# Moving the second block's layer-norm scale and bias for row-half 1 from ScalarE and GpSimd to VectorE, with the semaphores that go with it

A Trainium2 kernel in raw Bass, reviewed for correctness before it was run.

## The reference

~~~python
import jax, jax.numpy as jnp
from jax import lax
import numpy as np
import math
D_MODEL = 2048
BATCH = 1
SEQ = 256
DEPTH = 1
ROPE_THETA = 500000.0
NORM_EPS = 1e-6
BLOCK = 128
MAX_POS_OFFSET = 1024
MLA_HEADS = D_MODEL // 128
MLA_NOPE = 128
MLA_ROPE = 64
MLA_V = 128
MLA_QK = MLA_NOPE + MLA_ROPE
MLA_KV_RANK = D_MODEL // 4
MLA_WIDTH = MLA_HEADS * MLA_V
DIL_GROUPS = ((128, 1), (512, 4), (2048, 16))
DIL_N_GROUPS = 3
DIL_HEADS = D_MODEL // 256
DIL_HEAD_DIM = 128
DIL_ROT = DIL_HEAD_DIM // 4
DIL_WIDTH = DIL_HEADS * DIL_HEAD_DIM
DIL_QKV = 3 * DIL_N_GROUPS * DIL_WIDTH
IN_SIZES = (MLA_HEADS * MLA_QK, MLA_KV_RANK + MLA_ROPE, MLA_WIDTH, DIL_QKV, DIL_WIDTH, D_MODEL, D_MODEL)
IN_SPLITS = (3072, 3648, 5696, 14912, 15936, 17984)
IN_TOTAL = 20032
def rms_norm(x, g):
    xf = x.astype(jnp.float32)
    y = xf * lax.rsqrt(jnp.mean(jnp.square(xf), axis=-1, keepdims=True) + NORM_EPS)
    return (y * g.astype(jnp.float32)).astype(x.dtype)
def rotary(x, positions):
    r = x.shape[-1]
    inv_freq = 1.0 / (ROPE_THETA ** (jnp.arange(0, r, 2, dtype=jnp.float32) / r))
    ang = positions.astype(jnp.float32)[:, :, None, None] * inv_freq
    cos, sin = jnp.cos(ang), jnp.sin(ang)
    xf = x.astype(jnp.float32)
    x1, x2 = xf[..., : r // 2], xf[..., r // 2:]
    return jnp.concatenate([x1 * cos - x2 * sin, x2 * cos + x1 * sin], axis=-1).astype(x.dtype)
def partial_rotary(x, positions):
    return jnp.concatenate([rotary(x[..., :DIL_ROT], positions), x[..., DIL_ROT:]], axis=-1)
def causal_dense_attention(q, k, v):
    B, S, H, Dk = q.shape
    n_blk = S // BLOCK
    scale = Dk ** -0.5
    qb = jnp.moveaxis(q.reshape(B, n_blk, BLOCK, H, Dk), 1, 0)
    k_pos = jnp.arange(S)
    def one_block(args):
        q_blk, blk = args
        s = jnp.einsum('bqhd,bkhd->bhqk', q_blk, k, preferred_element_type=jnp.float32) * scale
        q_pos = blk * BLOCK + jnp.arange(BLOCK)
        s = jnp.where(k_pos[None, :] <= q_pos[:, None], s, -jnp.inf)
        p = jax.nn.softmax(s, axis=-1)
        return jnp.einsum('bhqk,bkhd->bqhd', p.astype(v.dtype), v)
    out = lax.map(one_block, (qb, jnp.arange(n_blk)))
    return jnp.moveaxis(out, 0, 1).reshape(B, S, H, v.shape[-1])
def dilated_group_attention(q, k, v, window, dilation):
    B, S, H, D = q.shape
    n_steps = window // dilation
    span = dilation * BLOCK
    s_pad = -(-S // span) * span
    n_blk = s_pad // span
    def to_blocks(t):
        t = jnp.pad(t, ((0, 0), (0, s_pad - S), (0, 0), (0, 0)))
        t = jnp.swapaxes(t.reshape(B, s_pad // dilation, dilation, H, D), 1, 2)
        return t.reshape(B, dilation, n_blk, BLOCK, H, D)
    def with_prev(t):
        prev = jnp.pad(t[:, :, :-1], ((0, 0), (0, 0), (1, 0), (0, 0), (0, 0), (0, 0)))
        return jnp.concatenate([prev, t], axis=3)
    qb = to_blocks(q)
    kb = with_prev(to_blocks(k))
    vb = with_prev(to_blocks(v))
    s = jnp.einsum('brnqhd,brnkhd->brnhqk', qb, kb, preferred_element_type=jnp.float32) * (D ** -0.5)
    q_idx = BLOCK + jnp.arange(BLOCK)[:, None]
    k_idx = jnp.arange(2 * BLOCK)[None, :]
    rel = q_idx - k_idx
    band = (rel >= 0) & (rel <= n_steps)
    has_prev = (jnp.arange(n_blk) > 0)[:, None, None] | (k_idx >= BLOCK)[None]
    valid = band[None] & has_prev
    s = jnp.where(valid[None, None, :, None], s, -jnp.inf)
    m = jnp.max(s, axis=-1, keepdims=True)
    e = jnp.exp(s - m)
    l = jnp.sum(e, axis=-1, keepdims=True)
    o = jnp.einsum('brnhqk,brnkhd->brnqhd', (e / l).astype(v.dtype), vb)
    lse = jnp.swapaxes((m + jnp.log(l))[..., 0], 3, 4)
    def from_blocks(t):
        t = t.reshape((B, dilation, s_pad // dilation) + t.shape[4:])
        t = jnp.swapaxes(t, 1, 2)
        return t.reshape((B, s_pad) + t.shape[3:])[:, :S]
    return from_blocks(o), from_blocks(lse)
def mla_branch(q_all, kv_a, positions, g_kv, w_kv_b):
    B, S, _ = q_all.shape
    q = q_all.reshape(B, S, MLA_HEADS, MLA_QK)
    q = jnp.concatenate([q[..., :MLA_NOPE], rotary(q[..., MLA_NOPE:], positions)], axis=-1)
    c_kv = rms_norm(kv_a[..., :MLA_KV_RANK], g_kv)
    k_pe = rotary(kv_a[..., MLA_KV_RANK:][:, :, None, :], positions)
    kv = jnp.einsum('bsr,rhe->bshe', c_kv, w_kv_b.reshape(MLA_KV_RANK, MLA_HEADS, MLA_NOPE + MLA_V))
    k = jnp.concatenate([kv[..., :MLA_NOPE], jnp.broadcast_to(k_pe, (B, S, MLA_HEADS, MLA_ROPE))], axis=-1)
    v = kv[..., MLA_NOPE:]
    return causal_dense_attention(q, k, v).reshape(B, S, MLA_WIDTH)
def dilated_branch(qkv, positions):
    B, S, _ = qkv.shape
    qkv = qkv.reshape(B, S, 3, DIL_N_GROUPS * DIL_HEADS, DIL_HEAD_DIM)
    q = partial_rotary(qkv[:, :, 0], positions).reshape(B, S, DIL_N_GROUPS, DIL_HEADS, DIL_HEAD_DIM)
    k = partial_rotary(qkv[:, :, 1], positions).reshape(B, S, DIL_N_GROUPS, DIL_HEADS, DIL_HEAD_DIM)
    v = qkv[:, :, 2].reshape(B, S, DIL_N_GROUPS, DIL_HEADS, DIL_HEAD_DIM)
    outs, lses = [], []
    for g, (window, dilation) in enumerate(DIL_GROUPS):
        o, lse = dilated_group_attention(q[:, :, g], k[:, :, g], v[:, :, g], window, dilation)
        outs.append(o)
        lses.append(lse)
    wts = jax.nn.softmax(jnp.stack(lses, axis=0), axis=0)
    o = jnp.sum(wts[..., None] * jnp.stack(outs, axis=0).astype(jnp.float32), axis=0)
    return o.astype(qkv.dtype).reshape(B, S, DIL_WIDTH)
def first_inputs(seed: int = 0) -> dict:
    key = jax.random.key(seed)
    ks = jax.random.split(key, 16)
    def nrm(k, shape, fan_in):
        return jax.random.normal(k, shape, jnp.float32) * (fan_in ** -0.5)
    x = jax.random.normal(ks[0], (BATCH, SEQ, D_MODEL), jnp.float32)
    c = jax.random.normal(ks[1], (BATCH, D_MODEL), jnp.float32)
    offset = jax.random.randint(ks[2], (BATCH, 1), 0, MAX_POS_OFFSET, dtype=jnp.int32)
    positions = jnp.arange(SEQ, dtype=jnp.int32)[None, :] + offset
    w_ada = nrm(ks[3], (DEPTH, D_MODEL, 3 * D_MODEL), D_MODEL)
    b_ada = 0.02 * jax.random.normal(ks[4], (DEPTH, 3 * D_MODEL), jnp.float32)
    g_pre = 1.0 + 0.02 * jax.random.normal(ks[5], (DEPTH, D_MODEL), jnp.float32)
    g_post = 1.0 + 0.02 * jax.random.normal(ks[6], (DEPTH, D_MODEL), jnp.float32)
    w_in = nrm(ks[7], (DEPTH, D_MODEL, IN_TOTAL), D_MODEL)
    g_kv = 1.0 + 0.02 * jax.random.normal(ks[8], (DEPTH, MLA_KV_RANK), jnp.float32)
    w_kv_b = nrm(ks[9], (DEPTH, MLA_KV_RANK, MLA_HEADS * (MLA_NOPE + MLA_V)), MLA_KV_RANK)
    w_mla_proj = nrm(ks[10], (DEPTH, MLA_WIDTH, D_MODEL), MLA_WIDTH)
    w_dil_proj = nrm(ks[11], (DEPTH, DIL_WIDTH, D_MODEL), DIL_WIDTH)
    w_o = nrm(ks[12], (DEPTH, D_MODEL, D_MODEL), D_MODEL)
    return {'x': x, 'c': c, 'positions': positions, 'w_ada': w_ada, 'b_ada': b_ada,
            'g_pre': g_pre, 'g_post': g_post, 'w_in': w_in, 'g_kv': g_kv, 'w_kv_b': w_kv_b,
            'w_mla_proj': w_mla_proj, 'w_dil_proj': w_dil_proj, 'w_o': w_o}
def first_block(x, c, positions, w_ada, b_ada, g_pre, g_post, w_in, g_kv, w_kv_b,
              w_mla_proj, w_dil_proj, w_o):
    for layer in range(DEPTH):
        mod = jnp.einsum('bd,de->be', jax.nn.silu(c), w_ada[layer]) + b_ada[layer]
        shift, scale, gate = jnp.split(mod, 3, axis=-1)
        h = rms_norm(x, g_pre[layer]) * (1.0 + scale[:, None, :]) + shift[:, None, :]
        proj = jnp.einsum('bsd,de->bse', h, w_in[layer])
        q_mla, kv_a, z_mla, qkv_dil, z_dil, gl_mla, gl_dil = jnp.split(proj, IN_SPLITS, axis=-1)
        a = mla_branch(q_mla, kv_a, positions, g_kv[layer], w_kv_b[layer]) * jax.nn.silu(z_mla)
        y_mla = jnp.einsum('bse,ed->bsd', a, w_mla_proj[layer])
        bb = dilated_branch(qkv_dil, positions) * jax.nn.silu(z_dil)
        y_dil = jnp.einsum('bse,ed->bsd', bb, w_dil_proj[layer])
        merged = jax.nn.sigmoid(gl_mla) * y_mla + jax.nn.sigmoid(gl_dil) * y_dil
        out = jnp.einsum('bsd,de->bse', merged, w_o[layer])
        x = x + gate[:, None, :] * rms_norm(out, g_post[layer])
    return x
DEPTH_2 = 2
N_A_LAYERS = DEPTH_2 // 2
N_B_LAYERS = DEPTH_2 - N_A_LAYERS
HEAD_DIM = 128
N_HEADS = D_MODEL // HEAD_DIM
N_KV_A = 4
GROUP_A = N_HEADS // N_KV_A
IDX_HEADS = 16
IDX_DIM = 64
INDEX_TOPK = 256
PLE_DIM = 256
ROPE_THETA_2 = 10000.0
A_BLOCK = 64
B_BLOCK = 128
LN_EPS = 1e-5
DN_ALPHA = (2 * DEPTH_2) ** 0.25
DN_BETA = (8 * DEPTH_2) ** -0.25
ATTN_W = N_HEADS * HEAD_DIM
KV_W_A = N_KV_A * HEAD_DIM
A_SPLITS = (ATTN_W, KV_W_A, KV_W_A, ATTN_W, IDX_HEADS * IDX_DIM, IDX_HEADS, IDX_DIM)
A_IN_WIDTH = sum(A_SPLITS)
NEG_BIG = -1e30
def _split(h, sizes):
    idx, acc = [], 0
    for s in sizes[:-1]:
        acc += s
        idx.append(acc)
    return jnp.split(h, idx, axis=-1)
def _layer_norm(x, g, b):
    xf = x.astype(jnp.float32)
    mu = jnp.mean(xf, axis=-1, keepdims=True)
    var = jnp.mean(jnp.square(xf - mu), axis=-1, keepdims=True)
    y = (xf - mu) * lax.rsqrt(var + LN_EPS) * g.astype(jnp.float32) + b.astype(jnp.float32)
    return y.astype(x.dtype)
def _rope(x, pos):
    half = x.shape[-1] // 2
    inv = ROPE_THETA_2 ** (-jnp.arange(half, dtype=jnp.float32) / half)
    ang = pos.astype(jnp.float32)[..., None] * inv
    cos = jnp.cos(ang)[:, :, None, :]
    sin = jnp.sin(ang)[:, :, None, :]
    xf = x.astype(jnp.float32)
    x1, x2 = xf[..., :half], xf[..., half:]
    return jnp.concatenate([x1 * cos - x2 * sin, x2 * cos + x1 * sin], axis=-1).astype(x.dtype)
def _to_blocks(a, blk):
    b, s = a.shape[0], a.shape[1]
    return a.reshape(b, s // blk, blk, *a.shape[2:]).swapaxes(0, 1)
def _dsa_mixer(x, pos, w_in, w_out):
    B, S, _ = x.shape
    h = x @ w_in
    q, k, v, g, qi, wi, ki = _split(h, A_SPLITS)
    q = _rope(q.reshape(B, S, N_HEADS, HEAD_DIM), pos)
    k = _rope(k.reshape(B, S, N_KV_A, HEAD_DIM), pos)
    v = v.reshape(B, S, N_KV_A, HEAD_DIM)
    qi = _rope(qi.reshape(B, S, IDX_HEADS, IDX_DIM), pos)
    ki = _rope(ki.reshape(B, S, 1, IDX_DIM), pos)[:, :, 0]
    wi = wi.astype(jnp.float32) * (IDX_HEADS ** -0.5 * IDX_DIM ** -0.5)
    k_top = min(INDEX_TOPK, S // 4)
    n_blk = S // A_BLOCK
    key_pos = jnp.arange(S)
    scale = HEAD_DIM ** -0.5
    def block(args):
        i, qb, qib, wib = args
        t = i * A_BLOCK + jnp.arange(A_BLOCK)
        dots = jnp.einsum('bqhd,bsd->bqhs', qib, ki, preferred_element_type=jnp.float32)
        score = jnp.einsum('bqhs,bqh->bqs', jax.nn.relu(dots), wib)
        causal = key_pos[None, :] <= t[:, None]
        score = jnp.where(causal[None], score, NEG_BIG)
        _, sel = lax.top_k(score, k_top)
        valid = sel <= t[None, :, None]
        ks = jax.vmap(lambda kb, ib: kb[ib])(k, sel)
        vs = jax.vmap(lambda vb, ib: vb[ib])(v, sel)
        qg = qb.reshape(B, A_BLOCK, N_KV_A, GROUP_A, HEAD_DIM)
        s = jnp.einsum('bqgrd,bqkgd->bqgrk', qg, ks, preferred_element_type=jnp.float32) * scale
        s = jnp.where(valid[:, :, None, None, :], s, -jnp.inf)
        pr = jax.nn.softmax(s, axis=-1).astype(vs.dtype)
        o = jnp.einsum('bqgrk,bqkgd->bqgrd', pr, vs)
        return o.reshape(B, A_BLOCK, ATTN_W)
    o = lax.map(block, (jnp.arange(n_blk), _to_blocks(q, A_BLOCK),
                        _to_blocks(qi, A_BLOCK), _to_blocks(wi, A_BLOCK)))
    o = o.swapaxes(0, 1).reshape(B, S, ATTN_W)
    return (o * jax.nn.silu(g)) @ w_out
def _stick_breaking_mixer(x, k, v, w_q, w_out):
    B, S, _ = x.shape
    q, g = _split(x @ w_q, (ATTN_W, ATTN_W))
    q = q.reshape(B, S, N_HEADS, HEAD_DIM)
    n_blk = S // B_BLOCK
    key_pos = jnp.arange(S)
    scale = HEAD_DIM ** -0.5
    def block(args):
        i, qb = args
        t = i * B_BLOCK + jnp.arange(B_BLOCK)
        z = jnp.einsum('bqhd,bshd->bhqs', qb, k, preferred_element_type=jnp.float32) * scale
        strict = (key_pos[None, :] < t[:, None])[None, None]
        log_keep = jnp.where(strict, jax.nn.log_sigmoid(-z), 0.0)
        between = lax.cumsum(log_keep, axis=3, reverse=True) - log_keep
        a = jnp.where(strict, jnp.exp(jax.nn.log_sigmoid(z) + between), 0.0)
        o = jnp.einsum('bhqs,bshd->bqhd', a.astype(v.dtype), v)
        return o.reshape(B, B_BLOCK, ATTN_W)
    o = lax.map(block, (jnp.arange(n_blk), _to_blocks(q, B_BLOCK)))
    o = o.swapaxes(0, 1).reshape(B, S, ATTN_W)
    return (o * jax.nn.silu(g)) @ w_out
def second_inputs(seed: int = 0) -> dict:
    key = jax.random.key(seed)
    ks = jax.random.split(key, 14)
    f32 = jnp.float32
    d_in = D_MODEL ** -0.5
    x = jax.random.normal(ks[0], (BATCH, SEQ, D_MODEL), f32)
    p = jax.random.normal(ks[1], (DEPTH_2, BATCH, SEQ, PLE_DIM), f32)
    offs = jax.random.randint(ks[2], (BATCH, 1), 0, 4096, dtype=jnp.int32)
    positions = (offs + jnp.arange(SEQ, dtype=jnp.int32)[None, :]).astype(jnp.int32)
    w_in_a = jax.random.normal(ks[3], (N_A_LAYERS, D_MODEL, A_IN_WIDTH), f32) * d_in
    w_out_a = jax.random.normal(ks[4], (N_A_LAYERS, ATTN_W, D_MODEL), f32) * (ATTN_W ** -0.5 * DN_BETA)
    w_q_b = jax.random.normal(ks[5], (N_B_LAYERS, D_MODEL, 2 * ATTN_W), f32) * d_in
    w_kv_b = jax.random.normal(ks[6], (D_MODEL, 2 * ATTN_W), f32) * d_in
    w_out_b = jax.random.normal(ks[7], (N_B_LAYERS, ATTN_W, D_MODEL), f32) * (ATTN_W ** -0.5 * DN_BETA)
    ln_g = 1.0 + 0.02 * jax.random.normal(ks[8], (DEPTH_2, D_MODEL), f32)
    ln_b = 0.02 * jax.random.normal(ks[9], (DEPTH_2, D_MODEL), f32)
    w_ple = jax.random.normal(ks[10], (DEPTH_2, PLE_DIM, D_MODEL), f32) * PLE_DIM ** -0.5
    w_ple_gate = jax.random.normal(ks[11], (DEPTH_2, D_MODEL, D_MODEL), f32) * d_in
    return {"x": x, "p": p, "positions": positions,
            "w_in_a": w_in_a, "w_out_a": w_out_a,
            "w_q_b": w_q_b, "w_kv_b": w_kv_b, "w_out_b": w_out_b,
            "ln_g": ln_g, "ln_b": ln_b, "w_ple": w_ple, "w_ple_gate": w_ple_gate}
def second_block(x, p, positions, w_in_a, w_out_a, w_q_b, w_kv_b, w_out_b,
              ln_g, ln_b, w_ple, w_ple_gate):
    B, S, _ = x.shape
    k_b = None
    v_b = None
    for i in range(DEPTH_2):
        if i < N_A_LAYERS:
            y = _dsa_mixer(x, positions, w_in_a[i], w_out_a[i])
        else:
            j = i - N_A_LAYERS
            y = _stick_breaking_mixer(x, k_b, v_b, w_q_b[j], w_out_b[j])
        x = _layer_norm(DN_ALPHA * x + y, ln_g[i], ln_b[i])
        x = x + (p[i] @ w_ple[i]) * jax.nn.sigmoid(x @ w_ple_gate[i])
        if i == N_A_LAYERS - 1:
            kb, vb = _split(x @ w_kv_b, (ATTN_W, ATTN_W))
            k_b = kb.reshape(B, S, N_HEADS, HEAD_DIM)
            v_b = vb.reshape(B, S, N_HEADS, HEAD_DIM)
    return x
def setup_inputs(seed=0):
    out = dict(first_inputs(seed))
    for name, value in second_inputs(seed + 1).items():
        if name != "x":
            out[name + "_2"] = value
    return out
def reference(
    x, c, positions, w_ada, b_ada, g_pre, g_post, w_in, g_kv, w_kv_b, w_mla_proj, w_dil_proj,
    w_o, p_2, positions_2, w_in_a_2, w_out_a_2, w_q_b_2, w_kv_b_2, w_out_b_2, ln_g_2, ln_b_2,
    w_ple_2, w_ple_gate_2,
):
    x = first_block(
        x, c, positions, w_ada, b_ada, g_pre, g_post, w_in, g_kv, w_kv_b, w_mla_proj,
        w_dil_proj, w_o,
    )
    return second_block(
        x, p_2, positions_2, w_in_a_2, w_out_a_2, w_q_b_2, w_kv_b_2, w_out_b_2, ln_g_2, ln_b_2,
        w_ple_2, w_ple_gate_2,
    )
_drawn_inputs = setup_inputs
def setup_inputs(seed=0):
    import zlib
    import numpy as np
    out = dict(_drawn_inputs(seed))
    spreads = {}
    factors = {'g_pre': 4.191, 'g_post': 5.315, 'g_kv': 8.0}
    for name, (base, spread) in spreads.items():
        noise = np.random.default_rng([zlib.crc32(name.encode()), seed]).standard_normal(out[name].shape)
        drawn = base * np.exp(spread * noise) if base else spread * noise
        out[name] = __import__('jax').numpy.asarray(drawn.astype(out[name].dtype))
    for name, factor in factors.items():
        out[name] = (out[name] * factor).astype(out[name].dtype)
    return out
~~~

## The kernel before

This version passed the check below.

Parts that the change does not touch are left out, as marked.

~~~python
from contextlib import ExitStack
from collections import deque
import numpy as np
import concourse.bass as bass
from concourse import mybir
F32 = mybir.dt.float32
F32R = mybir.dt.float32r
I32 = mybir.dt.int32
ALU = mybir.AluOpType
ACT = mybir.ActivationFunctionType
AX = mybir.AxisListType.X
T = 256
D = 2048
KT = D // 128
NEG = -1e30
EPS = 1e-6
LN_EPS = 1e-5
ALPHA = 4 ** 0.25
INV_2PI = float(np.float32(1.0 / (2.0 * np.pi)))
MAGIC = 12582912.0
PI_A = 6.28125
PI_B = float(np.float32(np.round((2.0 * np.pi - PI_A) * 2.0 ** 22) / 2.0 ** 22))
PI_C = float(np.float32(2.0 * np.pi - PI_A - PI_B))
NRAW = 5
NADA = 4
NSPL = 3
AHEAD = NSPL - 1
R_MLA = (0, 32)
R_DIL = (32, 16)
R_A = (48, 64)
R_IDX = (112, 32)
NFREQ = 144
# ... lines 33 to 51 left out
STARTED = (2, 0, 3, 1, 4, 5, 6, 7, 8, 9, GATE0)
RESIDENT = (0, 1)
PARTIAL = (9, 2, 3, 4, 5, GATE0, 6, 7, 8)
OPENING = 4
OPEN_SLOTS = (*((n, 0) for n in STARTED), (0, 2), (1, 2), (2, 2), (3, 2),
# ... lines 57 to 59 left out
SEGMENTS = {n: ((0, 2), (2, 8), (8, 12)) for n in PARTIAL}
WHOLE = frozenset([*range(OPENING), 6, 9, 12, 15, 18, 21, 27])
SOURCES = {"w_in": ("w_in", 0), "w_ada": ("w_ada", 0), "w_kv_b": ("w_kv_b", 0), "w_mla": ("w_mla_proj", 0),
# ... lines 63 to 146 left out
BEHIND = {
# ... lines 148 to 186 left out
AFTER = {
# ... lines 188 to 210 left out
KIND = job_kinds()
# ... lines 212 to 240 left out
def signals(job, step):
# ... lines 242 to 250 left out
    if kind == "st":
        return {3: {"log_made": 3}, 6: {"decayed": 1}, 7: {"exped": 1}}.get(step, {})
    if kind == "silu":
        return {"silued": 1}
    if kind == "mk":
        return {"mv_copied": 1}
    if kind == "lat":
        return {2: {"side_hi": 2}}.get(step, {})
    if kind == "row":
        return {"x_hi": 1, "x_lo": 1}
    if kind in ("mx", "nx"):
        return {"x_hi": 1}
    if kind == "open":
        return {"x_hi": 1, "x_lo": 1}
    if kind == "np":
        return {"rows_made": 1} if step == 0 or job == "np0" else {"rows_made": 1, "rows_gp": 1}
    if kind == "topk":
        return {"ranked": 1} if step < 4 or 8 <= step < 16 else {"penned": 1} if step in (7, 19) else {}
    return {}
def product_runs():
    runs, slots = {}, []
    def run(name, cols=512, operand="X", k0=0, k1=KT):
        runs[name] = (cols, operand, k0, k1)
    def part(name, k0, k1):
        slots.extend((name, k) for k in range(k0, k1, 2))
    def whole_run(name, cols=512, operand="X", k1=KT):
        run(name, cols, operand, 0, k1)
        part(name, 0, k1)
    first = [f"d0{x}{g}" for g in range(3) for x in "qkv"] + ["d0z", "m0z"]
    for n, k in OPEN_SLOTS:
        if n in RESIDENT:
# ... lines 282 to 346 left out
NAT_RUNS = frozenset([f"d{u}{x}{g}" for u in range(2) for x in "qk" for g in range(3)] + ["kv0", "ka"]
# ... lines 348 to 453 left out
def first_and_second_block(nc, i, out):
# ... lines 455 to 461 left out
    def sem(name):
        return ctx.enter_context(nc.semaphore(name))
    def sb(name, where, shape, dt=F32):
        return nc.alloc_sbuf_tensor_at(name, shape, dt, offset=where)
    P = [ctx.enter_context(nc.psum_tensor(f"G{n}", [128, 512], F32)) for n in range(4)]
    P += [ctx.enter_context(nc.psum_tensor(f"A{n}", [128, 512], F32)) for n in range(4)]
# ... lines 468 to 470 left out
    XH = sb("XH", 53376, [128, KT, T], F32R)
    XL = sb("XL", 69760, [128, KT, T], F32R)
    FT = sb("FT", 86144, [128, KT, T])
# ... lines 474 to 497 left out
    BH = sb("BH", 157312, [128, 8, T], F32R)
    BL = sb("BL", 165504, [128, 8, T], F32R)
# ... lines 500 to 512 left out
    CH = sb("CH", 210688, [128, 4, T], F32R)
    CL = sb("CL", 214784, [128, 4, T], F32R)
# ... lines 515 to 518 left out
    GL = [dil[:, 4096 * n:4096 * n + 4096].rearrange("p (q n) -> p q n", q=2) for n in range(2)]
    Xn = sb("Xn", 173696, [128, 2, D])
    GG = sb("GG", 190080, [128, D])
# ... lines 522 to 527 left out
    CP = sb("CP", 210560, [128, 3072])
# ... lines 529 to 538 left out
    LB = CP[:, 0:D]
    PL = CP[:, D:3072].rearrange("p (q n) -> p q n", q=2)
    LG = GG
# ... lines 542 to 545 left out
    m8 = st2[:, 64:80].rearrange("p (h n) -> p h n", h=2)
    strict = masks[:, 1, :]
    ln_stats = small[:, 0:48].rearrange("p (h c s) -> p h c s", h=2, c=4)
    ln_mean = small[:, 48:52].rearrange("p (h s) -> p h s", h=2)
    raw_landed = [sem(f"raw_landed{n}") for n in range(NRAW + NADA + OPENING)]
    c_landed, cols_landed, inv_landed, pos_landed = sem("c_landed"), sem("cols_landed"), sem("inv_landed"), sem("pos_landed")
    x_landed = [sem(f"x_landed{n}") for n in range(4)]
    csil_landed, ident_landed, mask_landed = sem("csil_landed"), sem("ident_landed"), sem("mask_landed")
    gk_landed, gp_landed, gb_landed, x2_landed, pT_landed = (sem(f"{n}_landed") for n in ("gk", "gp", "gb", "x2", "pT"))
    strict_landed, lg_landed, lb_landed, pl_landed = (sem(f"{n}_landed") for n in ("strict", "lg", "lb", "pl"))
    spilled = {(layer, c): sem(f"spilled{layer}{c}") for layer in range(2) for c in range(4)}
    out_landed = [sem(f"out_landed{n}") for n in range(4)]
    slot_done, half_done, side_full, squares_summed = (sem(n) for n in ("slot_done", "half_done", "side_full", "squares_summed"))
    moved = [sem(f"moved_G{n}") for n in range(4)] + [sem(f"moved_A{n}") for n in range(4)]
    hi_done, lo_done, modulated, gated = (sem(n) for n in ("hi_done", "lo_done", "modulated", "gated"))
    x_hi, x_lo, side_hi, rows_made, rows_gp = (sem(n) for n in ("x_hi", "x_lo", "side_hi", "rows_made", "rows_gp"))
    squared, sq_added, rst_root, normed, h_ready = (
        sem(n) for n in ("squared", "sq_added", "rst_root", "normed", "h_ready"))
    csil_done, ang_done, ang_abs, ang_cos, tables = (sem(n) for n in ("csil_done", "ang_done", "ang_abs", "ang_cos", "tables"))
    ones_set, kz_set = sem("ones_set"), sem("kz_set")
    cos_done, roped, doubled, negmaxed, exped, silued, mv_copied = (
        sem(n) for n in ("cos_done", "roped", "doubled", "negmaxed", "exped", "silued", "mv_copied"))
    lat_squared, lat_sum, lat_root, lat_normed = (sem(n) for n in ("lat_squared", "lat_sum", "lat_root", "lat_normed"))
    row_squared, rms_sum, rms_root, ln_var, ln_root, ln_ready, row_scaled, gained = (
        sem(n) for n in ("row_squared", "rms_sum", "rms_root", "ln_var", "ln_root", "ln_ready", "row_scaled", "gained"))
    log_made, decayed, ranked, penned = (sem(n) for n in ("log_made", "decayed", "ranked", "penned"))
    ple_added, vector_step, scalar_step = sem("ple_added"), sem("vector_step"), sem("scalar_step")
    def operand(name):
        return {"X": (XH, XL), "C": (CH, CL), "B": (BH, BL), "P": (None, None)}[runs[name][1]]
    def whole_operand(name):
        return pT[:, 2 * int(name[2]):2 * int(name[2]) + 2, :] if name[:2] == "pe" else FT
    def heads4(b, hf):
        return b[:, hf, :].rearrange("p (h d) -> p h d", h=4)
    def score_place(qb, h, by_half):
        if qb == 0:
            return A0, h * 128, h * 128
        if by_half:
            return (A1, A3)[h % 2], (h // 2) * 256, 512 + (h % 2) * 512 + (h // 2) * 256
        return (A1, A3)[h // 2], (h % 2) * 256, 512 + h * 256
    def head_tiles(S, by_half):
# ... lines 586 to 651 left out
    def tensor_program():
# ... lines 653 to 811 left out
        def weights_turned(job, step, S, count):
            pe.wait_ge(exped, after[(job, count, "exped")])
            tiles = head_tiles(S, job[0] == "m") if KIND[job] != "dil" else [S[:, n * 128:(n + 1) * 128] for n in range(9)]
            for n, f in enumerate(fill[(job, step)]):
# ... lines 816 to 835 left out
        def attention(job, step):
# ... lines 837 to 843 left out
            elif step == 5 and job[0] == "m":
                pe.wait_ge(mv_copied, after[(f"m{n}k1", 0, "mv_copied")])
                weighted_values(job, step, PT, lambda h, kb: mV[:, kb, h * 128:(h + 1) * 128])
            elif step == 5:
# ... lines 848 to 892 left out
                    ins = pe.matmul(P[A0][:, qb * 128:qb * 128 + 128], PT1[:, n * 128:(n + 1) * 128],
                                    dV[:, g, kb, h * 128:(h + 1) * 128], start=(n in (0, 3)), stop=(n in (2, 8)))
                ins.then_inc(side_full, 1)
            elif x == 5:
                bank, nth, _ = fill[(job, step - 1)][0]
                pe.wait_ge(moved[bank], nth)
                transposes(f[0], [S1[:, qb * 128:qb * 128 + 128] for qb in range(2)])
        def new_rows(job, step):
            if job[:2] == "mx":
                src, k = GL[0], 4 * int(job[2]) + 2 * step
                pe.wait_ge(rows_made, int(job[2]) + 1)
            else:
                src, k = Xn, 2 * step
                part_job, c = f"np{job[2]}", step // 2
                pe.wait_ge(rows_made, after[(part_job, c, "rows_made")] + 4)
                if c and part_job != "np0":
                    pe.wait_ge(rows_gp, after[(part_job, c, "rows_gp")])
            transposes(fill[(job, step)][0], [src[:, hf, (k + j) * 128:(k + j + 1) * 128] for j in range(2) for hf in range(2)])
        def index_scores(step):
            if step % 2:
                return
            qb = 0 if step < 4 else 1
            nk = 128 * (qb + 1)
            if step == 0:
                for x in (("qi0", 1), ("qi1", 1), ("qi2", 1), ("key", 2)):
                    for bank, nth, _ in fill[x]:
                        pe.wait_ge(moved[bank], nth)
            for r in range(2):
                bank, nth, _ = fill[("topk", step + r)][0]
                pe.wait_ge(moved[bank], nth - 1)
            for x in range(512 // nk):
                for r in range(2):
# ... lines 925 to 987 left out
    def scalar_program():
# ... lines 989 to 1001 left out
        def tile_rows(k):
            ac.wait_ge(normed, k + 1 if k < 2 else 3 + k // 4)
            ac.wait_ge(modulated, shift_no(k))
            ac.activation(FT[:, k, :], FT[:, k, :], ACT.Identity, bias=mods[:, k:k + 1],
                          scale=small[:, 40 + k:41 + k]).then_inc(h_ready, 1)
        def pair_rows(j):
            ac.wait_ge(h_ready, 2 * j + 2)
            ac.activation(XH[:, 2 * j:2 * j + 2, :], FT[:, 2 * j:2 * j + 2, :], ACT.Copy).then_inc(x_hi, 1)
        def take(n):
            if plan[n][0] != "w":
# ... lines 1012 to 1188 left out
        def new_tiles(job, step):
# ... lines 1190 to 1194 left out
            ac.activation(XH[:, k:k + 2, :], P[bank][:, :].rearrange("p (k n) -> p k n", k=2),
                          ACT.Copy).then_inc(x_hi, 1)
        def head_tiles_split(job, j):
            ac.wait_ge(slot_done, tile_reader(job, j) + 1)
# ... lines 1199 to 1202 left out
            ac.wait_ge(moved[f[0]], f[1])
            ac.activation(XH[:, 2 * j:2 * j + 2, :], FT[:, 2 * j:2 * j + 2, :], ACT.Copy).then_inc(x_hi, 1)
        def latent(step):
            b = nat[o.nat["kv0"]]
            if step == 0:
                for hf in range(2):
                    ac.wait_ge(moved[use["kv1"][hf][0]], use["kv1"][hf][1])
                    ac.activation(S1[:, 512 * hf:512 * hf + 512], b[:, hf, :], ACT.Square,
                                  accum_out=small[:, 16 + hf:17 + hf]).then_inc(lat_squared, 1)
                ac.wait_ge(lat_sum, 1)
                ac.activation(small[:, 20:22], small[:, 20:22], ACT.Sqrt).then_inc(lat_root, 1)
            elif step == 2:
                for n, (bank, nth, no) in enumerate(fill[("lat", 2)]):
                    ac.wait_ge(side_full, no)
                    ac.activation(CH[:, 2 * n:2 * n + 2, :], P[bank][:, :].rearrange("p (k n) -> p k n", k=2),
                                  ACT.Copy).then_inc(side_hi, 1)
        def rotary(step):
            if step == 0:
                ac.dma_start(inv, i["inv_freq"].to_broadcast([128, NFREQ])).then_inc(inv_landed, 16)
                for n in range(4):
                    p = i[("positions", "positions_2")[n // 2]]
# ... lines 1224 to 1233 left out
        def piece(job, step):
# ... lines 1235 to 1278 left out
                ac.activation(csil, csil, ACT.Silu).then_inc(csil_done, 1)
            elif kind == "topk" and fill[(job, step)]:
                bank, nth, no = fill[(job, step)][0]
                ac.wait_ge(side_full, no)
                if step not in (0, 1):
                    back = {8: 2, 9: 3}.get(step, step - 2)
                    ac.wait_ge(ranked, after[(job, back, "ranked")])
                ac.activation(S2[:, 512 * (step % 2):512 * (step % 2) + 512], P[bank][:, :],
                              ACT.Relu).then_inc(moved[bank], 1)
            elif kind == "rms":
                ac.wait_ge(rms_sum, 1)
                ac.activation(small[:, 20:22], small[:, 20:22], ACT.Sqrt).then_inc(rms_root, 1)
            elif kind == "ln":
                ac.wait_ge(ln_var, step + 1)
                ac.activation(small[:, 54:56], small[:, 52:54], ACT.Sqrt).then_inc(ln_root, 1)
            elif kind == "np" and job != "np0" and step:
                layer = int(job[2]) - 1
                d = Xn[:, 1, 512 * step:512 * step + 512]
                ac.wait_ge(ln_ready, layer + 1)
                ac.activation(d, d, ACT.Identity, bias=small[:, 59:60], scale=small[:, 57:58]).then_inc(row_scaled, 1)
        stick_step = [0, 0, 0]
        ac.dma_start(crow, i["c"][0:1, :]).then_inc(c_landed, 16)
        ac.dma_start(cols_, i["cols"][:, 0:48]).then_inc(cols_landed, 16)
        silu_of_c(0)
        squares(0)
        silu_of_c(1)
        for n in range(1, 4):
            squares(n)
        silu_of_c(2)
        silu_of_c(3)
        ac.wait_ge(moved[3], 1)
        ac.activation(rst, rst, ACT.Sqrt).then_inc(rst_root, 1)
        tile_rows(0)
        tile_rows(1)
        pair_rows(0)
# ... lines 1314 to 1320 left out
    def vector_program():
        ve = nc.vector
        step_no = [0]
        def own(ins):
            ins.then_inc(vector_step, 1)
            step_no[0] += 1
            return step_no[0]
        def take(n):
# ... lines 1329 to 1350 left out
            for kk in range(2):
# ... lines 1352 to 1359 left out
                else:
                    if kk:
                        ve.wait_ge(vector_step, t)
                    else:
                        ve.wait_ge(gated, o.ordinal[n] - 1)
# ... lines 1365 to 1373 left out
        def norm_rows(k, n):
            ve.tensor_tensor(FT[:, k:k + n, :], FT[:, k:k + n, :],
                             rst[:, None, :].to_broadcast([128, n, T]), ALU.mult).then_inc(normed, 1)
        def pair_rows(j):
            ve.wait_ge(x_hi, j + 1)
            ve.tensor_tensor(XL[:, 2 * j:2 * j + 2, :], FT[:, 2 * j:2 * j + 2, :],
                             XH[:, 2 * j:2 * j + 2, :].bitcast(F32), ALU.subtract).then_inc(x_lo, 1)
        def product_done(name, hf):
            if hf == 0:
# ... lines 1383 to 1391 left out
        def move_part(name):
# ... lines 1393 to 1396 left out
            for hf in range(2):
# ... lines 1398 to 1400 left out
                bank = use[name][hf][0]
                ve.tensor_tensor(e[:, hf, :], P[bank][:, :], e[:, hf, :], ALU.add).then_inc(moved[bank], 1)
        def move_with_part(name, dst, n):
            for hf in range(2):
# ... lines 1405 to 1408 left out
                ve.tensor_tensor(dst[:, hf, :], P[bank][:, :], part[PARTIAL.index(n)][:, hf, :],
                                 ALU.add).then_inc(moved[bank], 1)
        def move(name):
            if name[0] == "p" and name[2] == "_":
# ... lines 1413 to 1436 left out
            elif name[:2] == "od":
                c = int(name[2])
                for hf in range(2):
# ... lines 1440 to 1449 left out
                    ins = ve.tensor_tensor(d0, d0, d1, ALU.add)
                ins.then_inc(rows_made, 1)
            elif name[:2] == "oo":
                c = int(name[2])
                s = slice(512 * c, 512 * c + 512)
                for hf in range(2):
                    ve.wait_ge(row_squared, 2 * c + hf + 1)
                    if c == 0 and hf == 0:
                        ve.wait_ge(vector_step, gg_step[3])
                    bank = use[name][hf][0]
                    ve.tensor_tensor(GL[1][:, hf, s], P[bank][:, :], GG[:, s], ALU.mult).then_inc(moved[bank], 1)
            elif name[:2] in ("oa", "ob"):
                c = int(name[2])
                for hf in range(2):
                    d = Xn[:, hf, 512 * c:512 * c + 512]
                    product_done(name, hf)
                    bank, nth = use[name][hf]
                    ve.scalar_tensor_tensor(out=d, in0=d, scalar=ALPHA, in1=P[bank][:, :],
                                            op0=ALU.mult, op1=ALU.add).then_inc(moved[bank], 1)
                    ve.wait_ge(moved[bank], nth)
                    stats_step[0] = own(ve.bn_stats(out=ln_stats[:, hf, c, :], in_=d))
            elif name[:2] == "pg":
                layer, c = int(name[2]), int(name[3])
                ve.wait_ge(pl_landed, 16 * (4 * layer + c + 1))
                if c:
                    ve.wait_ge(rows_gp, after[(f"np{layer + 1}", c, "rows_gp")])
                ve.wait_ge(rows_made, after[(f"np{layer + 1}", c, "rows_made")] + 4)
                for hf in range(2):
                    bank, nth = use[name][hf]
                    ve.wait_ge(moved[bank], nth)
                    t = own(ve.tensor_tensor(Gd[0][:, hf, :], Gd[0][:, hf, :], PL[:, hf, :], ALU.mult))
                    ve.wait_ge(vector_step, t)
                    d = Xn[:, hf, 512 * c:512 * c + 512]
                    ve.tensor_tensor(d, d, Gd[0][:, hf, :], ALU.add).then_inc(ple_added, 1)
        def rope(job):
            no = after[(job, 0, "roped")]
            for hf in range(2):
                x, ta, tb, c, s, y = rope_views(job, hf)
                bank, nth = use[row_source(job)][hf]
                ve.wait_ge(moved[bank], nth)
                if no == 2 and hf == 0:
# ... lines 1491 to 1495 left out
                ve.wait_ge(cos_done, no - 1 + hf)
                ve.wait_ge(vector_step, t)
                ve.tensor_tensor(y[:, :, 0, :], ta[:, :, 0, :], tb[:, :, 0, :], ALU.subtract)
                ve.tensor_tensor(y[:, :, 1, :], ta[:, :, 1, :], tb[:, :, 1, :], ALU.add).then_inc(roped, 1)
        def turned_rows(job, step, dst):
            bank, nth, no = fill[(job, step)][1]
# ... lines 1502 to 1513 left out
        def attention(job, step):
# ... lines 1515 to 1534 left out
            elif step == 3:
                ve.wait_ge(exped, after[(job, 3, "exped")])
                recip_step[job] = own(ve.reciprocal(st[:, 24:32], st[:, 16:24]))
            elif step == 4:
                weights_moved(job, step, PT)
            elif step == 6:
                rows = S[:, 0:1024].rearrange("p (q n) -> p q n", q=2)
                ve.wait_ge(vector_step, recip_step[job])
                if job[0] == "m" and n == 0:
                    ve.wait_ge(silued, after[("sm", 0, "silued")])
                else:
                    for bank, nth in use[f"m{n}z" if job[0] == "m" else f"ag{n}"]:
# ... lines 1547 to 1558 left out
        def dilated(job, step):
            h, x = step // 6, step % 6
            u = int(job[3])
            if x == 1:
                if u == 0 and h == 0:
                    ve.wait_ge(mask_landed, 16)
                for f, so, w, g0, ng, m0 in zip(fill[(job, step - 1)], (0, 384, 896), (128, 256, 256), (1, 1, 3),
                                                (3, 2, 1), (0, 128, 128)):
                    ve.wait_ge(side_full, f[2])
                    ve.tensor_tensor(S1[:, so:so + ng * w].rearrange("p (g n) -> p g n", g=ng),
                                     P[f[0]][:, 0:ng * w].rearrange("p (g n) -> p g n", g=ng),
                                     masks[:, g0:g0 + ng, m0:m0 + w], ALU.add).then_inc(moved[f[0]], 1)
                ve.wait_ge(moved[f[0]], f[1])
                ve.tensor_reduce(st1[:, 0:1], S1[:, 0:384], AX, ALU.max)
                t = own(ve.tensor_reduce(st1[:, 1:2], S1[:, 384:1152], AX, ALU.max))
                ve.wait_ge(vector_step, t)
                ve.tensor_scalar(st1[:, 8:10], st1[:, 0:2], -(128 ** -0.5), None, ALU.mult).then_inc(negmaxed, 1)
            elif x == 2:
                ve.wait_ge(exped, after[(job, step, "exped")])
                recip_step[job] = own(ve.reciprocal(st1[:, 24:26], st1[:, 16:18]))
            elif x == 3:
                weights_moved(job, step, PT1)
            elif x == 4:
                ve.wait_ge(vector_step, recip_step[job])
                if h == 0 and u == 0:
                    ve.wait_ge(silued, after[("sd", 0, "silued")])
                elif h == 0:
                    for bank, nth in use["d1z"]:
# ... lines 1587 to 1638 left out
        def index_rows(step):
# ... lines 1640 to 1668 left out
            if step in (7, 19):
# ... lines 1670 to 1672 left out
                ve.wait_ge(vector_step, t)
                ve.tensor_tensor(p, p, mask_of(0, qb, nk), ALU.add).then_inc(penned, 1)
        def new_tiles(job, step):
            k = 4 * int(job[2]) + 2 * step if job[:2] == "mx" else 2 * step
            bank, nth, no = fill[(job, step)][0]
            ve.wait_ge(x_hi, after[(job, step, "x_hi")])
            ve.tensor_tensor(XL[:, k:k + 2, :], P[bank][:, :].rearrange("p (k n) -> p k n", k=2),
                             XH[:, k:k + 2, :].bitcast(F32), ALU.subtract).then_inc(moved[bank], 1)
        def latent(step):
            b = nat[o.nat["kv0"]]
            if step == 0:
                ve.wait_ge(lat_squared, 2)
                ve.tensor_scalar(small[:, 20:22], small[:, 16:18], 1.0 / 512, EPS, ALU.mult, ALU.add).then_inc(lat_sum, 1)
                ve.wait_ge(lat_root, 1)
                recip_step["lat"] = own(ve.reciprocal(small[:, 18:20], small[:, 20:22]))
            elif step == 1:
                ve.wait_ge(vector_step, recip_step["lat"])
                ve.wait_ge(gk_landed, 16)
                for hf in range(2):
# ... lines 1692 to 1694 left out
            else:
                for n, (bank, nth, no) in enumerate(fill[("lat", 2)]):
                    ve.wait_ge(side_hi, n + 1)
                    ve.tensor_tensor(CL[:, 2 * n:2 * n + 2, :], P[bank][:, :].rearrange("p (k n) -> p k n", k=2),
                                     CH[:, 2 * n:2 * n + 2, :].bitcast(F32), ALU.subtract).then_inc(moved[bank], 1)
        def doubled_rows(job, step):
# ... lines 1701 to 1709 left out
            elif step == 1:
                ve.wait_ge(roped, after[(job, 0, "roped")])
                for hf in range(2):
                    ins = ve.tensor_copy(b[:, hf, x + 64:x + 128], b[:, hf, x:x + 64])
# ... lines 1714 to 1722 left out
        def rotary(step):
            flat = "p h f -> p (h f)"
            af, kf = ang.rearrange(flat), turns.rearrange(flat)
            if step == 1:
                ve.wait_ge(pos_landed, 64)
                ve.wait_ge(inv_landed, 16)
                t = own(ve.tensor_copy(posf[:, :], posi[:, :]))
                ve.wait_ge(vector_step, t)
                for hf in range(2):
                    ve.tensor_scalar(ang[:, hf, 0:48], inv[:, 0:48], posf[:, hf:hf + 1], None, ALU.mult)
                    t = own(ve.tensor_scalar(ang[:, hf, 48:], inv[:, 48:], posf[:, 2 + hf:3 + hf], None, ALU.mult))
                ve.wait_ge(vector_step, t)
                t = own(ve.tensor_scalar(turns, ang, INV_2PI, MAGIC, ALU.mult, ALU.add))
                ve.wait_ge(vector_step, t)
                recip_step["rot"] = own(ve.tensor_scalar(turns, turns, MAGIC, None, ALU.subtract))
            elif step == 2:
                t = recip_step["rot"]
                for cst in (PI_A, PI_B, PI_C):
                    ve.wait_ge(vector_step, t)
                    t = own(ve.scalar_tensor_tensor(out=af, in0=kf, scalar=-cst, in1=af, op0=ALU.mult, op1=ALU.add))
                ve.wait_ge(vector_step, t)
                ve.tensor_scalar(af, af, 3.1415925, -3.1415925, ALU.min, ALU.max).then_inc(ang_done, 1)
            elif step == 3:
                ve.wait_ge(ang_abs, 1)
                ve.tensor_scalar(kf, kf, -1.0, float(np.float32(np.pi / 2)), ALU.mult, ALU.add).then_inc(ang_cos, 1)
        def gate_rows(c):
            s = slice(512 * c, 512 * c + 512)
            bank, nth, no = fill[("gg", c)][0]
            ve.wait_ge(side_full, no)
            if c == 0:
                ve.wait_ge(gb_landed, 16)
                ve.wait_ge(gp_landed, 16)
            ve.tensor_tensor(gbb[:, s], P[bank][:, :], gbb[:, s], ALU.add).then_inc(moved[bank], 1)
            ve.wait_ge(moved[bank], nth)
            gg_step.append(own(ve.tensor_tensor(GG[:, s], GG[:, s], gbb[:, s], ALU.mult)))
        def post_norm():
            ve.wait_ge(row_squared, 8)
            for hf in range(2):
                t = own(ve.tensor_reduce(small[:, 8 + hf:9 + hf], small[:, 4 * hf:4 * hf + 4], AX, ALU.add))
            ve.wait_ge(vector_step, t)
            ve.tensor_scalar(small[:, 20:22], small[:, 8:10], 1.0 / D, EPS, ALU.mult, ALU.add).then_inc(rms_sum, 1)
            ve.wait_ge(rms_root, 1)
            t = own(ve.reciprocal(small[:, 18:20], small[:, 20:22]))
            ve.wait_ge(vector_step, t)
            ve.wait_ge(x2_landed, 16)
        def centred(c, hf):
            s = slice(512 * c, 512 * c + 512)
            d = Xn[:, hf, s]
            return own(ve.scalar_tensor_tensor(out=d, in0=d, scalar=ln_mean[:, hf, 0:1], in1=LG[:, s],
                                               op0=ALU.subtract, op1=ALU.mult))
        def layer_norm(layer):
            ve.wait_ge(vector_step, stats_step[0])
            for hf in range(2):
                t = own(ve.bn_aggr(out=small[:, 48 + 2 * hf:50 + 2 * hf], in_=small[:, 24 * hf:24 * hf + 24]))
            ve.wait_ge(vector_step, t)
            ve.tensor_scalar(small[:, 52:54], ln_mean[:, :, 1], LN_EPS, None, ALU.add).then_inc(ln_var, 1)
            ve.wait_ge(lg_landed, 16 * (layer + 1))
            ve.wait_ge(lb_landed, 16 * (layer + 1))
            for hf in range(2):
                early[hf] = centred(0, hf)
            ve.wait_ge(ln_root, layer + 1)
            t = own(ve.reciprocal(small[:, 56:58], small[:, 54:56]))
            ve.wait_ge(vector_step, t)
            ve.scalar_tensor_tensor(out=small[:, 58:60], in0=ln_mean[:, :, 0], scalar=-1.0, in1=small[:, 56:58],
                                    op0=ALU.mult, op1=ALU.mult).then_inc(ln_ready, 1)
        def new_rows(job, c):
            s = slice(512 * c, 512 * c + 512)
            if job == "np0":
                for hf in range(2):
                    ins = ve.scalar_tensor_tensor(out=Xn[:, hf, s], in0=GL[1][:, hf, s], scalar=small[:, 18 + hf:19 + hf],
                                                  in1=Xn[:, hf, s], op0=ALU.mult, op1=ALU.add)
                ins.then_inc(rows_made, 1)
                return
            for hf in (1, 0) if c == 0 else (0,):
                ve.wait_ge(vector_step, early[hf] if c == 0 else centred(c, hf))
                d = Xn[:, hf, s]
                ins = ve.scalar_tensor_tensor(out=d, in0=d, scalar=small[:, 56 + hf:57 + hf], in1=LB[:, s],
                                              op0=ALU.mult, op1=ALU.add)
            ins.then_inc(rows_made, 1)
        def piece(job, step):
            kind = KIND[job]
            if kind == "open":
                pair_rows(step)
            elif kind == "rst":
                norm_rows(4 * step, 4)
            elif kind in ("qk", "mq", "qi"):
                if step == 0:
                    rope(job)
                elif job != "qi2":
                    turned_rows(job, step, transposed(job))
# ... lines 1813 to 1828 left out
            elif kind == "row":
                ve.wait_ge(x_hi, after[(job, step, "x_hi")])
                ve.tensor_tensor(XL[:, 2 * step:2 * step + 2, :], FT[:, 2 * step:2 * step + 2, :],
                                 XH[:, 2 * step:2 * step + 2, :].bitcast(F32), ALU.subtract).then_inc(x_lo, 1)
            elif kind == "xr":
                c = int(job[2])
# ... lines 1835 to 1847 left out
        for n in range(2):
            ve.wait_ge(squared, 2 * n + 2)
            ve.tensor_tensor(sqx[:, 8 * n:8 * n + 4, :], sqx[:, 8 * n:8 * n + 4, :], sqx[:, 8 * n + 4:8 * n + 8, :],
                             ALU.add).then_inc(sq_added, 1)
        take(0)
        take(1)
        ve.wait_ge(squares_summed, 1)
        ve.tensor_scalar(rst, P[3][:, 0:T], 1.0 / D, EPS, ALU.mult, ALU.add).then_inc(moved[3], 1)
        ve.wait_ge(rst_root, 1)
        t = own(ve.reciprocal(rst, rst))
        ve.wait_ge(vector_step, t)
        norm_rows(0, 1)
        norm_rows(1, 1)
# ... lines 1861 to 1872 left out
    def gpsimd_program():
# ... lines 1874 to 1892 left out
        def piece(job, step):
# ... lines 1894 to 1910 left out
            elif kind == "p1":
                gp.wait_ge(slot_done, 66)
                gp.wait_ge(lo_done, o.rank[65] + 1)
                gp.wait_ge(modulated, sum(x[0] == "ada" for x in plan))
                gp.dma_start(gk, i["g_kv"][0:1, :].to_broadcast([128, 512])).then_inc(gk_landed, 16)
                gp.memset(kz[:, :, :], 0.0).then_inc(kz_set, 1)
            elif kind == "p2" and step == 0:
                for bank, nth, _ in fill[("mla3", 7)]:
                    gp.wait_ge(moved[bank], nth)
                gp.dma_start(GG[:, :], i["g_post"][0:1, :].to_broadcast([128, D])).then_inc(gp_landed, 16)
                gp.dma_start(gbb[:, :], i["b_ada"][0:1, 4096:6144].to_broadcast([128, D])).then_inc(gb_landed, 16)
            elif kind == "p2":
                gp.wait_ge(slot_done, last_slot("om3") + 1)
                gp.dma_start(Xn[:, :, :], i["x"][0].rearrange("(h p) n -> p h n", p=128)).then_inc(x2_landed, 16)
                gp.dma_start(pT[:, :, :], i["pT"]).then_inc(pT_landed, 16)
            elif kind == "p3":
                gp.wait_ge(rows_made, 8)
                gp.wait_ge(slot_done, last_slot("qi0") + 1)
                gp.dma_start(strict, i["masks"][:, 4, :]).then_inc(strict_landed, 16)
                gp.dma_start(LG[:, :], i["ln_g_2"][0:1, :].to_broadcast([128, D])).then_inc(lg_landed, 16)
            elif kind == "lb":
                for f in fill[("st3", 11) if step else ("att3", 7)]:
                    gp.wait_ge(moved[f[0]], f[1])
                gp.dma_start(LB, i["ln_b_2"][step:step + 1, :].to_broadcast([128, D])).then_inc(lb_landed, 16)
            elif kind == "np" and job != "np0" and step:
                layer = int(job[2]) - 1
                s = slice(512 * step, 512 * step + 512)
                d = Xn[:, 1, s]
                if step == 1:
                    gp.wait_ge(lg_landed, 16 * (layer + 1))
                    gp.wait_ge(lb_landed, 16 * (layer + 1))
                gp.wait_ge(row_scaled, 3 * layer + step)
                gp.tensor_tensor(d, d, LG[:, s], ALU.mult).then_inc(gained, 1)
                gp.wait_ge(gained, 3 * layer + step)
                gp.tensor_tensor(d, d, LB[:, s], ALU.add).then_inc(rows_gp, 1)
                if step == 3 and layer == 0:
                    gp.wait_ge(rows_gp, 3)
                    gp.wait_ge(rows_made, after[("np1", 3, "rows_made")] + 4)
                    gp.dma_start(LG[:, :], i["ln_g_2"][1:2, :].to_broadcast([128, D])).then_inc(lg_landed, 16)
            elif kind == "pl":
                layer, c = step // 4, step % 4
                gp.wait_ge(spilled[(layer, c)], 16)
                if step % 4:
                    gp.wait_ge(ple_added, 2 * step)
                gp.dma_start(PL, i["spill"][layer, c]).then_inc(pl_landed, 16)
        gp.memset(ones[:, :], 1.0).then_inc(ones_set, 1)
        for kind, a, b in o.walk:
            if kind == "move":
                move(a)
            elif kind == "piece":
                piece(a, b)
    def sync_program():
        sp = nc.sync
        def load(n):
# ... lines 1965 to 1977 left out
        def store(c):
            sp.wait_ge(ple_added, 8 + 2 * c + 2)
            sp.dma_start(out[0].rearrange("(h p) n -> p h n", p=128)[:, :, 512 * c:512 * c + 512],
                         Xn[:, :, 512 * c:512 * c + 512]).then_inc(out_landed[c], 16)
        behind = {o.blocks[last_slot(f"pg1{c}")] + AHEAD + NRAW: c for c in range(3)}
        for n in range(4):
# ... lines 1984 to 1996 left out
_INS = ["x", "c", "positions", "b_ada", "g_post", "g_kv", "positions_2", "ln_g_2", "ln_b_2"]
def kernel(**inputs):
# ... lines 1999 to 2013 left out
    for name, a in given.items():
        arrays[f"in_{name}"] = a
        aps[name] = nc.dram_tensor(f"in_{name}", a.shape, mybir.dt.from_np(a.dtype), kind="ExternalInput").ap()
    aps["spill"] = nc.dram_tensor("spill", (2, 4, 128, 2, 512), F32, kind="Internal").ap()
    out = nc.dram_tensor("out_0", (1, T, D), F32, kind="ExternalOutput").ap()
# ... lines 2019 to 2022 left out
~~~

## The change

In the second block's layer norm, row-half 1 of column chunks 1 to 3 used to be normalised by a ScalarE activation followed by two GpSimd operations, while VectorE did the rest. This version lets VectorE do both halves of every chunk with the same two fused operations: subtract the mean and multiply by the gain, then multiply by the reciprocal deviation and add the bias. The hand-off semaphores `rows_gp`, `row_scaled`, `gained` and `ln_ready` go away, so `rows_made` alone announces a finished chunk. GpSimd keeps only the reload of the gain row for the second layer.

~~~diff
--- before.py
+++ after.py
@@ -262,9 +262,9 @@
         return {"x_hi": 1}
     if kind == "open":
         return {"x_hi": 1, "x_lo": 1}
     if kind == "np":
-        return {"rows_made": 1} if step == 0 or job == "np0" else {"rows_made": 1, "rows_gp": 1}
+        return {"rows_made": 1}
     if kind == "topk":
         return {"ranked": 1} if step < 4 or 8 <= step < 16 else {"penned": 1} if step in (7, 19) else {}
     return {}
 def product_runs():
@@ -557,18 +557,18 @@
     out_landed = [sem(f"out_landed{n}") for n in range(4)]
     slot_done, half_done, side_full, squares_summed = (sem(n) for n in ("slot_done", "half_done", "side_full", "squares_summed"))
     moved = [sem(f"moved_G{n}") for n in range(4)] + [sem(f"moved_A{n}") for n in range(4)]
     hi_done, lo_done, modulated, gated = (sem(n) for n in ("hi_done", "lo_done", "modulated", "gated"))
-    x_hi, x_lo, side_hi, rows_made, rows_gp = (sem(n) for n in ("x_hi", "x_lo", "side_hi", "rows_made", "rows_gp"))
+    x_hi, x_lo, side_hi, rows_made = (sem(n) for n in ("x_hi", "x_lo", "side_hi", "rows_made"))
     squared, sq_added, rst_root, normed, h_ready = (
         sem(n) for n in ("squared", "sq_added", "rst_root", "normed", "h_ready"))
     csil_done, ang_done, ang_abs, ang_cos, tables = (sem(n) for n in ("csil_done", "ang_done", "ang_abs", "ang_cos", "tables"))
     ones_set, kz_set = sem("ones_set"), sem("kz_set")
     cos_done, roped, doubled, negmaxed, exped, silued, mv_copied = (
         sem(n) for n in ("cos_done", "roped", "doubled", "negmaxed", "exped", "silued", "mv_copied"))
     lat_squared, lat_sum, lat_root, lat_normed = (sem(n) for n in ("lat_squared", "lat_sum", "lat_root", "lat_normed"))
-    row_squared, rms_sum, rms_root, ln_var, ln_root, ln_ready, row_scaled, gained = (
-        sem(n) for n in ("row_squared", "rms_sum", "rms_root", "ln_var", "ln_root", "ln_ready", "row_scaled", "gained"))
+    row_squared, rms_sum, rms_root, ln_var, ln_root = (
+        sem(n) for n in ("row_squared", "rms_sum", "rms_root", "ln_var", "ln_root"))
     log_made, decayed, ranked, penned = (sem(n) for n in ("log_made", "decayed", "ranked", "penned"))
     ple_added, vector_step, scalar_step = sem("ple_added"), sem("vector_step"), sem("scalar_step")
     def operand(name):
         return {"X": (XH, XL), "C": (CH, CL), "B": (BH, BL), "P": (None, None)}[runs[name][1]]
@@ -904,10 +904,8 @@
             else:
                 src, k = Xn, 2 * step
                 part_job, c = f"np{job[2]}", step // 2
                 pe.wait_ge(rows_made, after[(part_job, c, "rows_made")] + 4)
-                if c and part_job != "np0":
-                    pe.wait_ge(rows_gp, after[(part_job, c, "rows_gp")])
             transposes(fill[(job, step)][0], [src[:, hf, (k + j) * 128:(k + j + 1) * 128] for j in range(2) for hf in range(2)])
         def index_scores(step):
             if step % 2:
                 return
@@ -1290,13 +1288,8 @@
                 ac.activation(small[:, 20:22], small[:, 20:22], ACT.Sqrt).then_inc(rms_root, 1)
             elif kind == "ln":
                 ac.wait_ge(ln_var, step + 1)
                 ac.activation(small[:, 54:56], small[:, 52:54], ACT.Sqrt).then_inc(ln_root, 1)
-            elif kind == "np" and job != "np0" and step:
-                layer = int(job[2]) - 1
-                d = Xn[:, 1, 512 * step:512 * step + 512]
-                ac.wait_ge(ln_ready, layer + 1)
-                ac.activation(d, d, ACT.Identity, bias=small[:, 59:60], scale=small[:, 57:58]).then_inc(row_scaled, 1)
         stick_step = [0, 0, 0]
         ac.dma_start(crow, i["c"][0:1, :]).then_inc(c_landed, 16)
         ac.dma_start(cols_, i["cols"][:, 0:48]).then_inc(cols_landed, 16)
         silu_of_c(0)
@@ -1470,10 +1463,8 @@
                     stats_step[0] = own(ve.bn_stats(out=ln_stats[:, hf, c, :], in_=d))
             elif name[:2] == "pg":
                 layer, c = int(name[2]), int(name[3])
                 ve.wait_ge(pl_landed, 16 * (4 * layer + c + 1))
-                if c:
-                    ve.wait_ge(rows_gp, after[(f"np{layer + 1}", c, "rows_gp")])
                 ve.wait_ge(rows_made, after[(f"np{layer + 1}", c, "rows_made")] + 4)
                 for hf in range(2):
                     bank, nth = use[name][hf]
                     ve.wait_ge(moved[bank], nth)
@@ -1780,22 +1771,22 @@
             ve.wait_ge(lb_landed, 16 * (layer + 1))
             for hf in range(2):
                 early[hf] = centred(0, hf)
             ve.wait_ge(ln_root, layer + 1)
-            t = own(ve.reciprocal(small[:, 56:58], small[:, 54:56]))
-            ve.wait_ge(vector_step, t)
-            ve.scalar_tensor_tensor(out=small[:, 58:60], in0=ln_mean[:, :, 0], scalar=-1.0, in1=small[:, 56:58],
-                                    op0=ALU.mult, op1=ALU.mult).then_inc(ln_ready, 1)
+            ve.wait_ge(vector_step, own(ve.reciprocal(small[:, 56:58], small[:, 54:56])))
         def new_rows(job, c):
             s = slice(512 * c, 512 * c + 512)
             if job == "np0":
                 for hf in range(2):
                     ins = ve.scalar_tensor_tensor(out=Xn[:, hf, s], in0=GL[1][:, hf, s], scalar=small[:, 18 + hf:19 + hf],
                                                   in1=Xn[:, hf, s], op0=ALU.mult, op1=ALU.add)
                 ins.then_inc(rows_made, 1)
                 return
-            for hf in (1, 0) if c == 0 else (0,):
-                ve.wait_ge(vector_step, early[hf] if c == 0 else centred(c, hf))
+            if c:
+                for hf in range(2):
+                    early[hf] = centred(c, hf)
+            for hf in range(2):
+                ve.wait_ge(vector_step, early[hf])
                 d = Xn[:, hf, s]
                 ins = ve.scalar_tensor_tensor(out=d, in0=d, scalar=small[:, 56 + hf:57 + hf], in1=LB[:, s],
                                               op0=ALU.mult, op1=ALU.add)
             ins.then_inc(rows_made, 1)
@@ -1931,23 +1922,11 @@
             elif kind == "lb":
                 for f in fill[("st3", 11) if step else ("att3", 7)]:
                     gp.wait_ge(moved[f[0]], f[1])
                 gp.dma_start(LB, i["ln_b_2"][step:step + 1, :].to_broadcast([128, D])).then_inc(lb_landed, 16)
-            elif kind == "np" and job != "np0" and step:
-                layer = int(job[2]) - 1
-                s = slice(512 * step, 512 * step + 512)
-                d = Xn[:, 1, s]
-                if step == 1:
-                    gp.wait_ge(lg_landed, 16 * (layer + 1))
-                    gp.wait_ge(lb_landed, 16 * (layer + 1))
-                gp.wait_ge(row_scaled, 3 * layer + step)
-                gp.tensor_tensor(d, d, LG[:, s], ALU.mult).then_inc(gained, 1)
-                gp.wait_ge(gained, 3 * layer + step)
-                gp.tensor_tensor(d, d, LB[:, s], ALU.add).then_inc(rows_gp, 1)
-                if step == 3 and layer == 0:
-                    gp.wait_ge(rows_gp, 3)
-                    gp.wait_ge(rows_made, after[("np1", 3, "rows_made")] + 4)
-                    gp.dma_start(LG[:, :], i["ln_g_2"][1:2, :].to_broadcast([128, D])).then_inc(lg_landed, 16)
+            elif kind == "np" and job == "np1" and step == 3:
+                gp.wait_ge(rows_made, after[("np1", 3, "rows_made")] + 4)
+                gp.dma_start(LG[:, :], i["ln_g_2"][1:2, :].to_broadcast([128, D])).then_inc(lg_landed, 16)
             elif kind == "pl":
                 layer, c = step // 4, step % 4
                 gp.wait_ge(spilled[(layer, c)], 16)
                 if step % 4:
~~~

## The check

The check is the build for the chip, then a run in the instruction-level simulator with its race detector on. The run must end, and the outputs must be finite and agree with the reference within bounds. The ways it can end:

A. it passes
B. a data race: two accesses to the same memory (SBUF, PSUM or DRAM) that nothing orders, a PSUM bank conflict among them
C. a semaphore race: a wait that different increments can meet, or an increment or clear that is not ordered with a wait and can change what the wait sees
D. deadlock or hang: instructions wait on each other for ever, whether the build finds the cycle, the simulator stops, or the run times out
E. NaN or inf turns up in an output or on the way
F. wrong values: finite, but they differ from the reference by more than the check allows
G. a read of memory that was never written or still holds another tile's data, or an access out of bounds
H. the build refuses the kernel: no space, an operand or instruction that the hardware rules do not allow, or a check of the builder such as low-precision accumulation
I. the chip stops the program with an error

## The review, before the run

**`rows_made` counts.** Only VectorE raises it in the code shown. The `od` moves give 4, np0 gives 4 (p3 waits for 8), np1 brings it to 12 and np2 to 16. `signals` still returns one per np step, so `after[("np1", c, "rows_made")] + 4` is 9 + c, as before. In `new_rows`, `ins` is now the half-1 operation, so the increment follows both halves. The half-0 write has no semaphore of its own. It relies on VectorE completing in order, as np0 and the old chunk 0 (`for hf in (1, 0)`) already did in the version that passed.

**Read after write on VectorE.** The Trainium skill's VectorE page says the pipeline drain does not make a same-engine read after write safe, so each such pair needs a wait.
- `centred(c, hf)` goes through `own`, and `ve.wait_ge(vector_step, early[hf])` stands before the operation that reads the same `d`. For c > 0 the two values are t and t+1, waited for in turn.
- For c = 0 they come from `layer_norm`, which sets `early` afresh for each layer. The values that np1 chunks 1 to 3 leave in `early` therefore cannot reach np2.
- `ve.wait_ge(vector_step, own(ve.reciprocal(...)))` emits the reciprocal while evaluating the argument, so the wait follows it. `small[:, 56:58]` is complete before use.
- `ln_mean` is covered by the wait after `bn_aggr`. The in-place write over `d` follows the wait on `stats_step[0]`.

**`LG` reload.** The writer is the GpSimd DMA and the readers are now only VectorE. The last read for np1 is `centred(3, 1)`. Its `vector_step` wait precedes the instruction that raises `rows_made` to 12, and GpSimd waits for that value before the DMA. Dropping `gp.wait_ge(rows_gp, 3)` is right because GpSimd no longer reads `LG`. VectorE's first `lg_landed` wait also precedes the second DMA through the same edge. The second layer waits for 32.

**`LB` and `PL`.** `lb` step 1 still waits for the st3 step 11 banks, which depend on the finished first layer. GpSimd has also passed `rows_made` 12, after every VectorE read of `LB`. `PL` steps 1–3 and 5–7 carry `ple_added` waits. Step 4 has none, so it leans on `spilled` and on what GpSimd waited for earlier. If it stands after np2 in the walk, it also stands after `lb` step 1: the old GpSimd np2 step 1 waited for `lb_landed` 32, and GpSimd itself issues that load. If it stands earlier, the removed np2 waits never protected it.

**`Xn` readers.** PE transposes wait for `rows_made`, which now covers both halves. `pg` waits for the same value and then adds in place, after the gate banks have moved. GpSimd and ScalarE no longer write `Xn` here, so the removed `rows_gp` waits protect nothing.

**`small`.** Columns 58:60 are neither written nor read in the code shown. `54:56` is rewritten only after `ln_var` 2, which VectorE raises after its first-layer reciprocal. The ScalarE readers of `56:60` are gone.

**Deadlock.** Every edge change is a removal, apart from waits on VectorE's own earlier steps. GpSimd's one remaining np wait existed before.

**Build.** The shortened tuples unpack four names from four and five from five. Every visible use of the removed semaphores is gone. A use in an unseen line would stop the build. Both inputs of the new VectorE operations start at partition 0, so the skill's different-quadrant hang does not arise.

**Numerics.** Half 1 becomes ((x − mean)·g)·rstd + b, the formula half 0 already used. It equals the old (x·rstd − mean·rstd)·g + b up to rounding. The top-k selection runs before any layer norm and cannot flip.

**Least trusted place.** It is the GpSimd stream after np1 and np2. It used to inherit ScalarE's progress through `row_scaled`, and of its np waits only the one for `rows_made` at np1 step 3 is left. The later GpSimd DMAs shown have explicit waits or follow `lb`, so no unordered pair was found.

Chances: A 92%, B 3%, C 1%, D 1%, E 0.5%, F 1%, G 0.5%, H 1%, I 0%.

Forecast: A

## The result

The version passed the check. It also gave the right result on a Trainium2 chip.

## Which parts matter

Each of these was run through the same check:

- the change without its part at lines 561 to 570 (from `x_hi, x_lo, side_hi, rows_made, rows_gp = (sem(n) for n in ("x_hi", "x`) of the kernel before: passed the check

## Why

The version passed, so what follows explains why the removed hand-offs were not needed.

**Both halves before the signal.** In `new_rows`, `ins` is the half-1 operation when `ins.then_inc(rows_made, 1)` is reached, and half 0 was issued before it on the same engine. `pe.wait_ge(rows_made, after[(part_job, c, "rows_made")] + 4)` and the same wait in the `pg` move therefore cover the whole chunk, provided VectorE completes its operations in order, as the old chunk 0 already assumed. The counts agree: four from `od`, four from np0, four from np1 (up to 12) and four from np2 (up to 16). Raising the semaphore from the half-0 operation would have let PE transpose half 1 before its final write (not run).

**The two VectorE operations on one slice.** The second operation reads what `centred` wrote in place. `ve.wait_ge(vector_step, early[hf])` orders them, because `centred` returns its own step number. The Trainium skill's VectorE page says that the drain between operations does not make such a read safe. Without the wait the pair would be unordered in chunks 1 to 3 (not run).

**Chunk 0 against chunks 1 to 3.** `layer_norm` centres chunk 0 early, and `if c:` keeps `new_rows` from centring it again. Without that guard, mean and gain would be applied twice to chunk 0 (not run). np1 leaves old step numbers in `early`, but `layer_norm` for the second layer replaces both before np2 uses them.

**The reload of `LG`.** The last first-layer read is `centred(3, 1)`. In code order VectorE waits for it, issues the operation that raises `rows_made` to 12, and only later reaches the second `layer_norm`, where it waits for `lg_landed` at 32. GpSimd waits for 12 through `gp.wait_ge(rows_made, after[("np1", 3, "rows_made")] + 4)` and then starts the DMA. The reload cannot overtake the reads, and neither engine waits for something behind its own block. GpSimd's own reads of `LG`, which stood before `gp.wait_ge(rows_gp, 3)`, no longer exist.

**Removed waits that nothing raises any more.** A `rows_gp` wait left in PE or VectorE would have stopped the build, since the name is no longer declared; with its declaration and its count in `signals` kept, it would have hung, since GpSimd no longer raises it (not run). All visible ones are gone.

**Numerics.** Half 1 now uses the formula half 0 already used, ((x − mean)·gain)·rstd + bias. This equals the former ScalarE and GpSimd chain up to rounding. The top-k selection is in the first layer's mixer, ahead of any layer norm, so the new rounding cannot change it.

**The part left out.** The change without its part at lines 561 to 570 keeps the old semaphore declarations, and it also passed. Trimming those two tuples is housekeeping and does not affect the pass. That run does not isolate the moved arithmetic or the removed waits.

**What is not settled.** No run isolates the new `new_rows` loop, the GpSimd branch or the dropped waits. The order that protects `PL` at `pl` step 4 runs partly through lines left out. The margin to the error bounds and the effect on speed are not shown.

## On a chip

A simulator pass with the race detector leaves open how the real engines overlap, such as the stale same-engine read on VectorE that the skill's VectorE page reports as measured on trn2; here `vector_step` waits stand between those pairs in the code. The result states that this version also gave the right values on a Trainium2 chip, but not how many runs were made or how long they took.

## The review in hindsight

The forecast was right. The deciding steps were the count of `rows_made` through 4, 8, 12 and 16, and the trace of the last `LG` read to the wait before its reload. The check that `layer_norm` "sets `early` afresh for each layer" showed that no old step number from np1 reaches np2. The open remark that a use of a removed semaphore in an unseen line would stop the build is closed by the pass.

The `PL` argument has one small gap. It says that, for an earlier place in the walk, "the removed np2 waits never protected it", but it does not treat the removed np1 waits. The old code closes this. The first-layer `pg` move of chunk 3 waited for `rows_gp`, so GpSimd's np1 waits were already met before the last first-layer read of `PL`, and they could not have ordered a DMA after that read. The conclusion is unaffected.

## What to carry to other kernels

When work moves from several engines onto one, list every removed wait and ask which access it ordered, including later DMAs on the engine that lost the work; before a wait goes, check for each access it ordered, directly or through later instructions, that the access has gone or that another edge covers it. Check that the remaining completion signal sits on the last of the combined operations. On VectorE, keep a semaphore wait between an in-place write and the operation that reads it, because the skill's VectorE page says the drain does not order them.
